# A change to a kernel

A Trainium2 kernel in Tile for eight cores. Each change is traced through the code before it is run; then its result is given, and at the end why.

## The inputs

From the reference program:

~~~python
D_MODEL = 1024
BATCH = 1
SEQ = 1024
DEPTH = 1
CHUNK = 128
SG_HEADS = 8
SG_WIDTH = D_MODEL
SG_HEAD_DIM = SG_WIDTH // SG_HEADS
CV_WIDTH = D_MODEL
CV_K = 31
FFN_DIM = 2816
FFN_K = 3
EPS = 1e-6
IN_COLS = 2 * SG_WIDTH + 2 * CV_WIDTH + 2 * D_MODEL
kernel_name = "hybrid_gmlp_conformer_convffn_encoder"
_drawn_inputs = setup_float32
def setup_float32(seed: int = 0) -> dict:
    key = jax.random.key(0)
    ks = jax.random.split(key, 20)
    f32 = jnp.float32
    L, D = DEPTH, D_MODEL
    def nrm(k, shape, scale):
        return jax.random.normal(k, shape, f32) * scale
    return {
        "x": jax.random.normal(ks[0], (BATCH, SEQ, D), f32),
        "norm1_g": 1.0 + nrm(ks[1], (L, D), 0.02),
        "w_in": nrm(ks[2], (L, D, IN_COLS), D ** -0.5),
        "sg_ln_g": 1.0 + nrm(ks[3], (L, SG_WIDTH), 0.02),
        "sg_ln_b": nrm(ks[4], (L, SG_WIDTH), 0.02),
        "sg_w": nrm(ks[5], (L, SG_HEADS, CHUNK, CHUNK), CHUNK ** -0.5),
        "sg_b": 1.0 + nrm(ks[6], (L, SG_HEADS, CHUNK), 0.1),
        "w_a_out": nrm(ks[7], (L, SG_WIDTH, D), SG_WIDTH ** -0.5),
        "cv_dw_w": nrm(ks[8], (L, CV_K, CV_WIDTH), CV_K ** -0.5),
        "cv_dw_b": nrm(ks[9], (L, CV_WIDTH), 0.02),
        "cv_ln_g": 1.0 + nrm(ks[10], (L, CV_WIDTH), 0.02),
        "cv_ln_b": nrm(ks[11], (L, CV_WIDTH), 0.02),
        "w_b_out": nrm(ks[12], (L, CV_WIDTH, D), CV_WIDTH ** -0.5),
        "w_o": nrm(ks[13], (L, D, D), D ** -0.5),
        "norm2_g": 1.0 + nrm(ks[14], (L, D), 0.02),
        "w_up": nrm(ks[15], (L, D, 2 * FFN_DIM), D ** -0.5),
        "ffn_dw_w": nrm(ks[16], (L, FFN_K, FFN_DIM), FFN_K ** -0.5),
        "ffn_dw_b": nrm(ks[17], (L, FFN_DIM), 0.02),
        "w_down": nrm(ks[18], (L, FFN_DIM, D), FFN_DIM ** -0.5),
        "final_g": 1.0 + nrm(ks[19], (D,), 0.02),
    }
def setup_float32(seed=0):
    import zlib
    import numpy as np
    out = dict(_drawn_inputs(seed))
    spreads = {}
    factors = {'norm1_g': 3.482,
     'sg_ln_g': 8.0,
     'sg_ln_b': 8.0,
     'cv_dw_b': 18.937,
     'cv_ln_g': 62.352,
     'cv_ln_b': 64.0,
     'norm2_g': 12.288,
     'ffn_dw_b': 16.894,
     'final_g': 8.047,
     'sg_b': 3.819}
    for name, (base, spread) in spreads.items():
        noise = np.random.default_rng([zlib.crc32(name.encode()), seed]).standard_normal(out[name].shape)
        drawn = base * np.exp(spread * noise) if base else spread * noise
        out[name] = __import__('jax').numpy.asarray(drawn.astype(out[name].dtype))
    for name, factor in factors.items():
        out[name] = (out[name] * factor).astype(out[name].dtype)
    return out
def setup_inputs():
    return {k: jnp.asarray(v).astype(jnp.bfloat16) for k, v in setup_float32(0).items()}
~~~

## The kernel

This version passes the check below.

~~~python
from contextlib import ExitStack
import concourse.bass as bass
import concourse.tile as tile
from concourse import mybir
from concourse.masks import make_identity
from concourse.replica_groups import get_cc_xor_peer_info
BF = mybir.dt.bfloat16
F32 = mybir.dt.float32
ACT = mybir.ActivationFunctionType
OP = mybir.AluOpType
ALL = ("core_a", "core_b", "hbm")
GROUPS = [list(range(8))]
P = 128
EPS = 1e-6
MB = [128, 128, 96]
def input_shard_spec():
    return {
        "cv_dw_w": (None, None, ALL),
        "cv_dw_b": (None, ALL),
        "ffn_dw_w": (None, None, ALL),
        "ffn_dw_b": (None, ALL),
        "x": (None, ALL, None),
    }
def kernel(tc: tile.TileContext, ins: dict, outs: list) -> None:
    nc = tc.nc
    out = outs[0]
    V, A, G, PE, SP = nc.vector, nc.scalar, nc.gpsimd, nc.tensor, nc.sync
    pid = SP.partition_id()
    with ExitStack() as ctx:
        sb = ctx.enter_context(tc.sbuf_pool(name="sb", bufs=1))
        ov = ctx.enter_context(tc.sbuf_pool(name="ov", bufs=1))
        rot = ctx.enter_context(tc.sbuf_pool(name="rot", bufs=2))
        ps = ctx.enter_context(tc.psum_pool(name="ps", bufs=6))
        pst = ctx.enter_context(tc.psum_pool(name="pst", bufs=2))
        ET = mybir.EngineType
        ctx.enter_context(tc.manual_schedule(engines={ET.PE, ET.Activation, ET.DVE, ET.SP, ET.Pool}))
        def after(dma, ins):
            tc.add_manual_dep(
                dma.ins,
                ins.ins.name,
                mybir.DependencyInfo(mybir.DependencyClass.Sync, mybir.DependencyReason.DATA),
                reason="pace",
            )
        def T(shape, dt, name):
            return sb.tile(list(shape), dt, name=name)
        def O(shape, dt, name, kb):
            return ov.tile(list(shape), dt, name=name, offset=int(kb * 1024))
        def MM(shape=(P, 512)):
            return ps.tile(list(shape), F32, tag="mm", name="mm")
        def TP():
            return pst.tile([P, 4, P], BF, tag="tp", name="tp")
        nrecv = T([P, 8, 1024], BF, "nrecv")
        uvrecv = T([P, 8, 256], BF, "uvrecv")
        grecv = T([P, 8, 256], BF, "grecv")
        crecv = T([P, 8, P], BF, "crecv")
        srecv = T([P, 8, 2], F32, "srecv")
        rrow = T([1, 8, 2, P], BF, "rrow")
        arecv = [T([P, 8, P], BF, f"arecv{b}") for b in range(3)]
        recvs = [nrecv, uvrecv, grecv, crecv, srecv, rrow, *arecv]
        w_in = ins["w_in"]
        xo = T([P, 1024], BF, "xo")
        SP.dma_start(out=xo[:], in_=ins["x"][0])
        g1 = T([P, 8], BF, "g1")
        SP.dma_start(out=g1[:], in_=ins["norm1_g"][0].rearrange("(k p) -> p k", p=P))
        win_ag = O([P, 8, 2, P], BF, "win_ag", 0)
        win_uv = O([P, 8, 256], BF, "win_uv", 4)
        win_gg = O([P, 8, 256], BF, "win_gg", 8)
        def wslice(c0, n, k0, k1):
            return w_in[0, k0 * P : k1 * P, bass.ds(pid * n + c0, n)].rearrange("(k p) c -> p k c", p=P)
        for k0 in (0, 4):
            for gi, c0 in ((1, 3072), (0, 2048)):
                SP.dma_start(out=win_ag[:, k0 : k0 + 4, gi, :], in_=wslice(c0, 128, k0, k0 + 4))
        taps = T([32, P], BF, "taps")
        G.memset(taps[:], 0.0)
        SP.dma_start(out=taps[0:31, :], in_=ins["cv_dw_w"][0])
        cvb = T([P, 1], BF, "cvb")
        SP.dma_start(out=cvb[:], in_=ins["cv_dw_b"].rearrange("o c -> c o"))
        warm = T([P, 512], BF, "warm")
        V.memset(warm[:], 0.0)
        wact = T([P, 1], F32, "wact")
        V.memset(wact[:], 0.0)
        A.activation(wact[:], wact[:], ACT.Gelu_apprx_tanh)
        ident = T([P, P], BF, "ident")
        make_identity(nc, ident[:])
        mhalf = T([P, 1], F32, "mhalf")
        G.memset(mhalf[:], -0.5)
        ones = T([P, P], BF, "ones")
        G.memset(ones[:], 1.0)
        identf = T([P, P], F32, "identf")
        V.tensor_copy(identf[:], ident[:])
        onesf = T([P, P], F32, "onesf")
        G.memset(onesf[:], 1.0)
        hT = O([P, 1056], BF, "hT", 26.5)
        G.memset(hT[:, 0:15], 0.0)
        G.memset(hT[:, 1039:1056], 0.0)
        def warmup(n):
            pm = MM()
            for _ in range(n):
                PE.matmul(pm[:], warm[:, 0:P], warm[:], start=True, stop=True)
        PIECES = [(0, 1), (1, 2), (2, 4), (4, 6), (6, 8)]
        nsems = 2 * len(PIECES) + 1 + 4 + 3 + 8
        with tc.collective(replica_groups=GROUPS, shared_outs=[t[:] for t in recvs], sems=nsems) as cc:
            sems = list(cc.sems)
            def send(dst, src, **kw):
                s = sems.pop()
                n = cc.remote_dma_broadcast_einops(dst, src, remote_sem=s, **kw)
                cc.wait_inc(s, n, acquire=[dst])
            def a2a(dst, src):
                send(dst, src, rearrange="R p S f -> S p R f")
            def ag(dst, src):
                send(dst, src, repeat="R p f -> S p R f")
            def rstd(ssq, n):
                t = rot.tile([P, 1], F32, name="rs_t")
                if n == 2:
                    G.tensor_scalar(t[:], ssq[:, 0:1], ssq[:, 1:2], EPS, OP.add, OP.add)
                else:
                    G.tensor_scalar(t[:], ssq[:, 0:1], EPS, None, OP.add)
                r = rot.tile([P, 1], F32, name="rs_r")
                G.tensor_tensor(r[:], t[:], mhalf[:], OP.pow)
                return r
            def sumsq(src, dst):
                junk = rot.tile([P, 512], BF, name="junk")
                A.activation(junk[:], src, ACT.Square, scale=1.0 / 32, accum_out=dst)
            nsend = T([P, 8, P], BF, "nsend")
            nfl = nsend[:].rearrange("p a b -> p (a b)")
            def transposes(src, h):
                tp = TP()
                for k in range(4):
                    PE.transpose(tp[:, k, :], src[:, (h * 4 + k) * P : (h * 4 + k + 1) * P], ident[:])
                return tp
            def send_T(src, g, k0, k1):
                tp = TP()
                for k in range(k0, k1):
                    PE.transpose(tp[:, k - k0, :], src[:, k * P : (k + 1) * P], ident[:])
                e = V.tensor_tensor(
                    nsend[:, k0:k1, :],
                    tp[:, 0 : k1 - k0, :],
                    g[:, k0:k1].unsqueeze(2).to_broadcast([P, k1 - k0, P]),
                    OP.mult,
                )
                sl = slice(k0 * P, k1 * P)
                ag(nrecv[:, :, sl], nfl[:, sl])
                return e
            def send_row(r, dst):
                pr = MM((1, P))
                PE.matmul(pr[:], r[:], identf[:], start=True, stop=True)
                rs = rot.tile([1, 2, P], BF, name="rs_row")
                V.tensor_copy(rs[:, 0, :], pr[:])
                V.tensor_tensor(rs[:, 1, :], pr[:], rs[:, 0, :], OP.subtract)
                ag(dst[:].rearrange("o r a t -> o r (a t)"), rs[:].rearrange("o a t -> o (a t)"))
            Rb = T([P, 1024], F32, "Rb")
            def bcast_row(row):
                for t in range(2):
                    pr = MM()
                    for a in range(2):
                        m = PE.matmul(
                            pr[:].rearrange("p (r t) -> p r t", r=4),
                            ones[0:1, :],
                            row[:, t * 4 : (t + 1) * 4, a, :],
                            start=(a == 0),
                            stop=(a == 1),
                        )
                    A.copy(Rb[:, t * 512 : (t + 1) * 512], pr[:])
                return m
            nr = nrecv[:].rearrange("p r (k t) -> p r k t", k=8)
            warmup(10)
            ss1 = T([P, 2], F32, "ss1")
            sumsq(xo[:, 0:512], ss1[:, 0:1])
            junkv = rot.tile([P, 512], BF, name="junk")
            V.scalar_tensor_tensor(
                junkv[:], xo[:, 512:1024], 1.0 / 1024, xo[:, 512:1024], OP.mult, OP.mult, accum_out=ss1[:, 1:2]
            )
            r1 = rstd(ss1, 2)
            nn = T([P, 1024], BF, "nn")
            V.tensor_scalar(nn[:, 0:512], xo[:, 0:512], r1[:], None, OP.mult)
            A.activation(nn[:, 512:1024], xo[:, 512:1024], ACT.Copy, scale=r1[:])
            first_ev = [send_T(nn, g1, *p) for p in PIECES][0]
            for k0 in (0, 4):
                d = SP.dma_start(out=win_uv[:, k0 : k0 + 4, :], in_=wslice(0, 256, k0, k0 + 4))
                if k0 == 0:
                    after(d, first_ev)
            wsc = MM((P, 4, 8))
            for b in range(4):
                for j in range(4):
                    PE.matmul(
                        wsc[32 * j : 32 * j + 32, b, :],
                        taps[:, 32 * b : 32 * b + 32],
                        ident[0:32, 8 * j : 8 * j + 8],
                        start=True,
                        stop=True,
                        tile_position=(0, 32 * j),
                    )
            e4 = T([P, 32], BF, "e4")
            for j in range(4):
                G.tensor_copy(e4[32 * j : 32 * j + 32, :], ident[32 * j : 32 * j + 32, 32 * j : 32 * j + 32])
            cw = T([P, 32, 32], BF, "cw")
            V.scalar_tensor_tensor(
                cw[:],
                e4[:].unsqueeze(1).to_broadcast([P, 32, 32]),
                0.5,
                wsc[:].rearrange("p b i -> p (b i)").unsqueeze(2).to_broadcast([P, 32, 32]),
                OP.mult,
                OP.mult,
            )
            warmup(1)
            agmm = []
            acc = {(gi, t): MM() for t in range(2) for gi in (1, 0)}
            for k in range(8):
                for (gi, t), pm in acc.items():
                    m = PE.matmul(
                        pm[:].rearrange("p (r t) -> p r t", r=4),
                        win_ag[:, k, gi, :],
                        nr[:, t * 4 : (t + 1) * 4, k, :],
                        start=(k == 0),
                        stop=(k == 7),
                    )
                    agmm.append(m)
            for k0 in (0, 4):
                d = SP.dma_start(out=win_gg[:, k0 : k0 + 4, :], in_=wslice(4096, 256, k0, k0 + 4))
                if k0 == 0:
                    after(d, agmm[0])
            sgw = O([P, 8, P], BF, "sgw", 20.5)
            SP.dma_start(out=sgw[:], in_=ins["sg_w"][0].rearrange("h i j -> i h j"))
            sgb = T([P, 8], BF, "sgb")
            SP.dma_start(out=sgb[:], in_=ins["sg_b"][0].rearrange("h i -> i h"))
            gB, bB = O([P, 1024], BF, "gB", 22.5), O([P, 1024], BF, "bB", 24.5)
            SP.dma_start(out=gB[:], in_=ins["sg_ln_g"].broadcast_to([P, 1024]))
            SP.dma_start(out=bB[:], in_=ins["sg_ln_b"].broadcast_to([P, 1024]))
            cg, cb, g2 = (T([P, 8], BF, n) for n in ("cg", "cb", "g2"))
            for t, n in ((cg, "cv_ln_g"), (cb, "cv_ln_b"), (g2, "norm2_g")):
                SP.dma_start(out=t[:], in_=ins[n][0].rearrange("(k p) -> p k", p=P))
            wa, wb, wo = (T([P, 8, 1024], BF, n) for n in ("wa", "wb", "wo"))
            def load_rows(w, name):
                v = ins[name][0].rearrange("(r p) c -> p r c", p=P)
                first = None
                for r in range(8):
                    for i in range(2):
                        sl = slice(i * 512, (i + 1) * 512)
                        d = SP.dma_start(out=w[:, r, sl], in_=v[:, r, sl])
                        first = first or d
                return first
            X = O([P, 4, 1032], BF, "X", 12)
            for t in range(2):
                tg = rot.tile([P, 512], BF, name="tg")
                A.activation(tg[:], acc[1, t][:], ACT.Tanh, scale=0.5)
                V.scalar_tensor_tensor(
                    hT[:, 15 + t * 512 : 15 + (t + 1) * 512], tg[:], 1.0, acc[0, t][:], OP.add, OP.mult
                )
            for j in range(4):
                for b in range(4):
                    (SP if b % 2 else G).dma_start(
                        out=X[32 * j : 32 * j + 32, b, 0:1031],
                        in_=hT[32 * b : 32 * b + 32, 8 * j : 8 * j + 1031],
                    )
            load_rows(wa, "w_a_out")
            load_rows(wb, "w_b_out")
            load_rows(wo, "w_o")
            wup = T([P, 8, 704], BF, "wup")
            for k0 in range(0, 8, 2):
                for i in range(2):
                    SP.dma_start(
                        out=wup[:, k0 : k0 + 2, i * 352 : (i + 1) * 352],
                        in_=ins["w_up"][0, k0 * P : (k0 + 2) * P, bass.ds(pid * 352 + i * 2816, 352)].rearrange(
                            "(k p) c -> p k c", p=P
                        ),
                    )
            fw, fb = T([P, 3, 3], BF, "fw"), T([P, 3], BF, "fb")
            G.memset(fw[:, 2, :], 0.0)
            G.memset(fb[:, 2:3], 0.0)
            for b in range(3):
                m = MB[b]
                SP.dma_start(out=fw[:m, b, :], in_=ins["ffn_dw_w"][0, :, b * P : b * P + m].rearrange("k c -> c k"))
                SP.dma_start(out=fb[:m, b : b + 1], in_=ins["ffn_dw_b"][:, b * P : b * P + m].rearrange("o c -> c o"))
            fg = T([P, 1024], BF, "fg")
            SP.dma_start(out=fg[:], in_=ins["final_g"][:].unsqueeze(0).broadcast_to([P, 1024]))
            wd = [T([P, 8, 1024], BF, "wd0"), wa, None]
            wdv = ins["w_down"][0].rearrange("(r f) c -> f r c", r=8)
            def load_wd(b):
                ds = []
                for r in range(8):
                    d = SP.dma_start(out=wd[b][: MB[b], r, :], in_=wdv[b * P : b * P + MB[b], r, :])
                    ds.append(d)
                return ds[0]
            wsT = O([P, 8, P], BF, "wsT", 28.75)
            for h in range(2):
                tp = TP()
                for k in range(4):
                    PE.transpose(tp[:, k, :], sgw[:, h * 4 + k, :], ident[:])
                V.tensor_copy(wsT[:, h * 4 : h * 4 + 4, :], tp[:])
            g2f = T([P, 8], F32, "g2f")
            V.tensor_copy(g2f[:], g2[:])
            fwf, fbf = T([P, 3, 3], F32, "fwf"), T([P, 3], F32, "fbf")
            sgbf = T([P, 8], F32, "sgbf")
            V.tensor_copy(sgbf[:], sgb[:])
            cgh, cbh = T([P, 8], F32, "cgh"), T([P, 8], F32, "cbh")
            V.tensor_scalar(cgh[:], cg[:], 0.5, None, OP.mult)
            V.tensor_scalar(cbh[:], cb[:], 0.5, None, OP.mult)
            def natural(w, c):
                pm = MM((P, 256))
                for k in range(8):
                    PE.matmul(pm[:], nr[:, c, k, :], w[:, k, :], start=(k == 0), stop=(k == 7))
                return pm
            uvsend = O([P, 8, 256], BF, "uvsend", 30.75)
            for c in range(8):
                A.activation(uvsend[:, c, :], natural(win_uv, c)[:], ACT.Gelu_apprx_tanh)
            a2a(uvrecv[:], uvsend[:])
            csend, csq = T([P, 8, P], BF, "csend"), T([P, 8, P], BF, "csq")
            for t in range(2):
                pc = MM()
                for i in range(8):
                    for b in range(4):
                        PE.matmul(
                            pc[32 * b : 32 * b + 32, :],
                            cw[:, b * 8 + i, :],
                            X[:, b, i + t * 512 : i + t * 512 + 512],
                            start=(i == 0),
                            stop=(i == 7),
                            tile_position=(0, 32 * b),
                        )
                sl = slice(t * 4, t * 4 + 4)
                pv = pc[:].rearrange("p (s t) -> p s t", s=4)
                A.activation(csend[:, sl, :], pv, ACT.Identity, bias=cvb[:, 0:1])
                V.tensor_tensor(csq[:, sl, :], csend[:, sl, :], csend[:, sl, :], OP.mult)
            a2a(crecv[:], csend[:])
            gsend = T([P, 8, 256], BF, "gsend")
            def gate(c):
                A.activation(gsend[:, c, :], natural(win_gg, c)[:], ACT.Tanh, scale=0.5)
            gate(0)
            pstat = MM((P, 8, 2))
            for s in range(8):
                PE.matmul(pstat[:, s, 0:1], csend[:, s, :], ones[:, 0:1], start=True, stop=True)
                PE.matmul(pstat[:, s, 1:2], csq[:, s, :], ones[:, 0:1], start=True, stop=True)
            ssend = T([P, 8, 2], F32, "ssend")
            V.tensor_copy(ssend[:], pstat[:])
            a2a(srecv[:], ssend[:])
            gate(1)
            gate(2)
            gate(3)
            st, mv = T([P, 2, 6], F32, "st"), T([P, 2], F32, "mv")
            vr = uvrecv[:].rearrange("p a b -> p (a b)")
            for i in range(2):
                V.bn_stats(st[:, i, :], vr[:, 1024 + i * 512 : 1536 + i * 512])
            V.bn_aggr(mv[:], st[:])
            rv = rstd(mv[:, 1:2], 1)
            vn = T([P, 1024], BF, "vn")
            V.tensor_scalar(vn[:], vr[:, 1024:2048], mv[:, 0:1], rv[:], OP.subtract, OP.mult)
            V.tensor_tensor(vn[:], vn[:], gB[:], OP.mult)
            V.tensor_tensor(vn[:], vn[:], bB[:], OP.add)
            gate(4)
            gate(5)
            sgu = T([P, 1024], BF, "sgu")
            pmx = []
            for i in range(2):
                pm = MM()
                for j in range(4):
                    h = i * 4 + j
                    PE.matmul(
                        pm[:, j * P : (j + 1) * P], wsT[:, h, :], vn[:, h * P : (h + 1) * P], start=True, stop=True
                    )
                pmx.append(pm)
            tot, sm = T([P, 2], F32, "tot"), T([P, 4], F32, "sm")
            V.tensor_reduce(tot[:], srecv[:].rearrange("p r f -> p f r"), mybir.AxisListType.X, OP.add)
            V.tensor_scalar(sm[:, 0:2], tot[:], 1.0 / 1024, None, OP.mult)
            V.tensor_tensor(sm[:, 2:3], sm[:, 0:1], sm[:, 0:1], OP.mult)
            V.tensor_tensor(sm[:, 3:4], sm[:, 1:2], sm[:, 2:3], OP.subtract)
            V.tensor_scalar(sm[:, 3:4], sm[:, 3:4], 0.0, None, OP.max)
            rc = rstd(sm[:, 3:4], 1)
            for h in range(8):
                if h == 3:
                    dgs = T([P, 2, P], F32, "dgs")
                    V.tensor_scalar(dgs[:, 0, :], identf[:], rc[:], None, OP.mult)
                    V.tensor_scalar(dgs[:, 1, :], dgs[:, 0, :], sm[:, 0:1], None, OP.mult)
                sl = slice(h * P, (h + 1) * P)
                V.scalar_tensor_tensor(
                    sgu[:, sl], pmx[h // 4][:, (h % 4) * P : (h % 4 + 1) * P], sgbf[:, h : h + 1], vr[:, sl], OP.add, OP.mult
                )
            gate(6)
            gate(7)
            a2a(grecv[:], gsend[:])
            def evac(tp, dst, h, eng=V):
                if eng is A:
                    A.copy(dst[:, h * 4 : h * 4 + 4, :], tp[:])
                else:
                    V.tensor_copy(dst[:, h * 4 : h * 4 + 4, :], tp[:])
            sguT = T([P, 8, P], BF, "sguT")
            evac(transposes(sgu, 0), sguT, 0, A)
            pb = MM((P, 2, P))
            PE.matmul(pb[:], onesf[:], dgs[:], start=True, stop=True)
            rb = T([P, 2, P], BF, "rb")
            V.tensor_copy(rb[:], pb[:])
            evac(transposes(sgu, 1), sguT, 1, A)
            wd[2] = O([P, 8, 1024], BF, "wd2", 0)
            def gated(pm, i, first, dst):
                V.scalar_tensor_tensor(
                    dst.rearrange("p (r c) -> p r c", r=2),
                    grecv[:, first + i * 2 : first + (i + 1) * 2, :],
                    1.0,
                    pm[:].rearrange("p (r c) -> p r c", r=2),
                    OP.add,
                    OP.mult,
                )
            pya = [MM(), MM()]
            for i, h in ((0, 0), (1, 0), (0, 1), (1, 1)):
                for r in range(h * 4, h * 4 + 4):
                    PE.matmul(
                        pya[i][:], sguT[:, r, :], wa[:, r, i * 512 : (i + 1) * 512], start=(r == 0), stop=(r == 7)
                    )
            cn, ct, cy = (O([P, 8, P], BF, n, kb) for n, kb in (("cn", 26.5), ("ct", 28.75), ("cy", 30.75)))
            sT = csq
            m1 = O([P, 1024], F32, "m1", 20.5)
            mg = vn
            mT = sguT
            for q in range(2):
                sl = slice(q * 4, q * 4 + 4)
                V.tensor_tensor(cn[:, sl, :], crecv[:, sl, :], rb[:, 0:1, :].to_broadcast([P, 4, P]), OP.mult)
                V.tensor_tensor(cn[:, sl, :], cn[:, sl, :], rb[:, 1:2, :].to_broadcast([P, 4, P]), OP.subtract)
                for r in range(q * 4, q * 4 + 4):
                    A.activation(ct[:, r, :], cn[:, r, :], ACT.Tanh, bias=cbh[:, r : r + 1], scale=cgh[:, r : r + 1])
                    G.tensor_scalar(cy[:, r, :], cn[:, r, :], cgh[:, r : r + 1], cbh[:, r : r + 1], OP.mult, OP.add)
            for q in range(2):
                for r in range(q * 4, q * 4 + 4, 2):
                    V.scalar_tensor_tensor(
                        sT[:, r : r + 2, :], ct[:, r : r + 2, :], 1.0, cy[:, r : r + 2, :], OP.add, OP.mult
                    )
                gated(pya[q], q, 0, m1[:, q * 512 : (q + 1) * 512])
            pyb = [MM(), MM()]
            pho = [MM(), MM()]
            def wb_mm(i, r0, r1):
                for r in range(r0, r1):
                    PE.matmul(
                        pyb[i][:], sT[:, r, :], wb[:, r, i * 512 : (i + 1) * 512], start=(r == 0), stop=(r == 7)
                    )
            def wo_mm(i, r0, r1):
                for r in range(r0, r1):
                    PE.matmul(
                        pho[i][:], mT[:, r, :], wo[:, r, i * 512 : (i + 1) * 512], start=(r == 0), stop=(r == 7)
                    )
            def merge(i):
                sl = slice(i * 512, (i + 1) * 512)
                m2 = rot.tile([P, 512], F32, name="f4", bufs=4)
                gated(pyb[i], i, 4, m2[:])
                V.tensor_tensor(mg[:, sl], m2[:], m1[:, sl], OP.add)
            wb_mm(0, 0, 8)
            merge(0)
            wb_mm(1, 0, 6)
            evac(transposes(mg, 0), mT, 0, A)
            wb_mm(1, 6, 8)
            merge(1)
            wo_mm(0, 0, 4)
            wo_mm(1, 0, 3)
            evac(transposes(mg, 1), mT, 1, A)
            wo_mm(1, 3, 4)
            wo_mm(0, 4, 8)
            hh = O([P, 1024], F32, "hh", 26.5)
            hb = sgu
            ss2 = T([P, 2], F32, "ss2")
            halves = [slice(i * 512, (i + 1) * 512) for i in range(2)]
            def hq(q):
                sl = slice(q * 256, (q + 1) * 256)
                V.scalar_tensor_tensor(
                    hb[:, sl], pho[q // 2][:, (q % 2) * 256 : (q % 2 + 1) * 256], 0.5, xo[:, sl], OP.mult, OP.add
                )
            hq(0)
            hq(1)
            wo_mm(1, 4, 7)
            send_T(hb, g2f, 0, 1)
            send_T(hb, g2f, 1, 2)
            wo_mm(1, 7, 8)
            hq(2)
            send_T(hb, g2f, 2, 4)
            hq(3)
            send_T(hb, g2f, 4, 6)
            send_T(hb, g2f, 6, 8)
            for i in range(2):
                V.scalar_tensor_tensor(hh[:, halves[i]], pho[i][:], 0.5, xo[:, halves[i]], OP.mult, OP.add)
                sumsq(hh[:, halves[i]], ss2[:, i : i + 1])
            r2 = rstd(ss2, 2)
            r2k = T([P, 1], F32, "r2k")
            G.tensor_copy(r2k[:], r2[:])
            warmup(1)
            V.tensor_copy(fwf[:], fw[:])
            V.tensor_copy(fbf[:], fb[:])
            def up(accs, c0, ks, hook=None):
                for k in ks:
                    for (b, t), pm in accs.items():
                        m = MB[b]
                        PE.matmul(
                            pm[:m].rearrange("p (r t) -> p r t", r=4),
                            wup[:, k, c0 + b * P : c0 + b * P + m],
                            nr[:, t * 4 : (t + 1) * 4, k, :],
                            start=(k == 0),
                            stop=(k == 7),
                        )
            gT = [O([P, 1026], BF, f"gT{b}", 34.75 + 2.25 * b) for b in range(3)]
            for b in range(3):
                G.memset(gT[b][:, 0:1], 0.0)
                G.memset(gT[b][:, 1025:1026], 0.0)
            def gate_out(accs):
                for (b, t), pm in accs.items():
                    m = MB[b]
                    sl = slice(t * 512, (t + 1) * 512)
                    V.tensor_tensor(gT[b][:m, 1 + t * 512 : 1 + (t + 1) * 512], pm[:m], Rb[:m, sl], OP.mult)
            g01 = {(b, t): MM() for b in range(2) for t in range(2)}
            up(g01, 0, range(0, 2))
            send_row(r2k, rrow)
            up(g01, 0, range(2, 6))
            mm = bcast_row(rrow)
            after(load_wd(0), mm)
            load_wd(1)
            load_wd(2)
            up(g01, 0, range(6, 8))
            gate_out(g01)
            asends = [rot.tile([P, 8, P], BF, name="asend", bufs=3) for b in range(3)]
            def conv_val(b, t):
                m = MB[b]
                o = t * 512
                ac = rot.tile([P, 512], F32, name="f4", bufs=4)
                A.activation(
                    ac[:m],
                    gT[b][:m, 1 + o : 513 + o],
                    ACT.Identity,
                    bias=fbf[:m, b : b + 1],
                    scale=fwf[:m, b, 1:2],
                )
                V.scalar_tensor_tensor(ac[:m], gT[b][:m, o : 512 + o], fwf[:m, b, 0:1], ac[:m], OP.mult, OP.add)
                V.scalar_tensor_tensor(ac[:m], gT[b][:m, 2 + o : 514 + o], fwf[:m, b, 2:3], ac[:m], OP.mult, OP.add)
                ge = rot.tile([P, 512], BF, name="tg")
                A.activation(ge[:m], ac[:m], ACT.Gelu_apprx_tanh)
                pv = {(b, t): MM()}
                up(pv, 352, range(8))
                V.tensor_tensor(
                    asends[b][:m, t * 4 : (t + 1) * 4, :],
                    ge[:m].rearrange("p (s t) -> p s t", s=4),
                    pv[b, t][:m].rearrange("p (s t) -> p s t", s=4),
                    OP.mult,
                )
            conv_val(0, 0)
            conv_val(0, 1)
            a2a(arecv[0][:], asends[0][:])
            g2t = {(2, t): MM() for t in range(2)}
            up(g2t, 0, range(8))
            gate_out(g2t)
            for b in (1, 2):
                for t in range(2):
                    conv_val(b, t)
                a2a(arecv[b][: MB[b]], asends[b][: MB[b]])
            py = [MM(), MM()]
            for b in range(3):
                m = MB[b]
                for i in range(2):
                    for r in range(8):
                        PE.matmul(
                            py[i][:],
                            arecv[b][:m, r, :],
                            wd[b][:m, r, i * 512 : (i + 1) * 512],
                            start=(b == 0 and r == 0),
                            stop=(b == 2 and r == 7),
                        )
            ss3 = T([P, 4], F32, "ss3")
            hf = m1
            pieces = [(0, 0, 512), (1, 512, 768), (1, 768, 1024)]
            for j, (i, c0, c1) in enumerate(pieces):
                V.scalar_tensor_tensor(
                    hh[:, c0:c1], py[i][:, c0 - i * 512 : c1 - i * 512], r2k[:], hh[:, c0:c1], OP.mult, OP.add
                )
                junk = rot.tile([P, 512], BF, name="junk")
                A.activation(
                    junk[:, 0 : c1 - c0], hh[:, c0:c1], ACT.Square, scale=1.0 / 32, accum_out=ss3[:, j : j + 1]
                )
                if i == 0:
                    V.tensor_tensor(hf[:, c0:c1], hh[:, c0:c1], fg[:, c0:c1], OP.mult)
            s01 = rot.tile([P, 1], F32, name="rs_t")
            G.tensor_tensor(s01[:], ss3[:, 0:1], ss3[:, 1:2], OP.add)
            G.tensor_tensor(ss3[:, 3:4], s01[:], ss3[:, 2:3], OP.add)
            r3 = rstd(ss3[:, 3:4], 1)
            V.tensor_tensor(hf[:, 512:1024], hh[:, 512:1024], fg[:, 512:1024], OP.mult)
            V.tensor_scalar(nfl[:, halves[0]], hf[:, halves[0]], r3[:], None, OP.mult)
            A.activation(nfl[:, halves[1]], hf[:, halves[1]], ACT.Copy, scale=r3[:])
            fsem = [[sems.pop() for _ in range(4)] for _ in range(2)]
            for arm in tc.SwitchCoreId([ET.Pool]):
                rank = arm.logical % 8
                peers = [get_cc_xor_peer_info(arm.logical - rank + r, r, node_id_4=arm.node_id_4) for r in range(1, 8)]
                for i in range(2):
                    if rank:
                        me = peers[rank - 1]
                        cc.remote_dma(
                            nrecv[:, rank, halves[i]],
                            nfl[:, halves[i]],
                            remote_sem=fsem[i][rank // 2],
                            pid=me.peer_pid,
                            routing_id=me.peer_routing_id,
                            dma_engine_mask=me.peer_dma_mask,
                        )
                    else:
                        for j in range(4):
                            rs = [r for r in (2 * j, 2 * j + 1) if r]
                            n = sum(bin(peers[r - 1].peer_dma_mask).count("1") for r in rs)
                            cc.wait_inc(fsem[i][j], n, acquire=[nrecv[:, rs[0] : rs[-1] + 1, halves[i]]])
            for i in range(2):
                sl = halves[i]
                SP.dma_start(out=out[0, 0:P, sl], in_=nfl[:, sl])
            for i, rs in ((0, (1, 2)), (0, (2, 4)), (0, (4, 6)), (0, (6, 8)), (1, (1, 2)), (1, (2, 4)), (1, (4, 6)), (1, (6, 8))):
                SP.dma_start(
                    out=out[0, rs[0] * P : rs[1] * P, halves[i]].rearrange("(r p) d -> p r d", p=P),
                    in_=nrecv[:, rs[0] : rs[1], halves[i]],
                )
~~~

## The check

Each version is built for the chip and then run in the instruction-level simulator with its race detector on. The run must end, and the outputs must be finite and agree with the reference within bounds. A version can fail by a data race, a semaphore race, a deadlock, NaN or inf, wrong values, a read of memory that it has not written, or a refusal by the build. The simulator fills memory that was never written with NaN and refuses most reads of bytes that still belong to an earlier tile. Tile gives a tile its slot at its first write; tiles of one tag take their slots in the order in which the code first writes them, while other ready work may be reordered; a deadlock over slots is found when the kernel is built. The race detector takes semaphore waits and drains, with what follows from them, as order. Queue order serves between TensorE's matmuls and transposes, except in the row-tile case below; on another engine it does not order a compute instruction's write after an earlier compute instruction's read, whatever the distance. It also counts as data races, when nothing orders them, two engines on one PSUM bank and 32-partition quadrant, reads included; two matmuls from different row tiles of one tiling mode into one bank and quadrant; and two Pool instructions in which different Q7 cores both read or both write the same 16 partitions, the cores being counted from each operand's start partition. A wait on an engine's compute instruction covers its earlier compute instructions. Most reads of SBUF or PSUM bytes last written under another tensor's name are refused, padding included.

## Change 1, to the kernel above

~~~diff
--- before.py
+++ after.py
@@ -241,7 +241,7 @@
                 return first
             X = O([P, 4, 1032], BF, "X", 12)
             for t in range(2):
-                tg = rot.tile([P, 512], BF, name="tg")
+                tg = rot.tile([P, 512], BF, name="tg", bufs=4)
                 A.activation(tg[:], acc[1, t][:], ACT.Tanh, scale=0.5)
                 V.scalar_tensor_tensor(
                     hT[:, 15 + t * 512 : 15 + (t + 1) * 512], tg[:], 1.0, acc[0, t][:], OP.add, OP.mult
@@ -506,12 +506,36 @@
             up(g01, 0, range(2, 6))
             mm = bcast_row(rrow)
             after(load_wd(0), mm)
+            load_wd(2)
             load_wd(1)
-            load_wd(2)
             up(g01, 0, range(6, 8))
             gate_out(g01)
             asends = [rot.tile([P, 8, P], BF, name="asend", bufs=3) for b in range(3)]
-            def conv_val(b, t):
+            w2 = wup[:].rearrange("p k (two c) -> p k two c", two=2)
+            pA = [MM(), MM()]
+            for t in range(2):
+                for k in range(8):
+                    PE.matmul(
+                        pA[t][:].rearrange("p (r t) -> p r t", r=4),
+                        w2[:, k, :, 256:320],
+                        nr[:, t * 4 : (t + 1) * 4, k, :],
+                        start=(k == 0),
+                        stop=(k == 7),
+                    )
+            pB = MM()
+            for k in range(8):
+                for j in range(4):
+                    gv, t = divmod(j, 2)
+                    PE.matmul(
+                        pB[32 * j : 32 * j + 32].rearrange("p (r t) -> p r t", r=4),
+                        w2[:, k, gv, 320:352],
+                        nr[:, t * 4 : (t + 1) * 4, k, :],
+                        start=(k == 0),
+                        stop=(k == 7),
+                        tile_position=(0, 32 * j),
+                    )
+            ges = {}
+            def conv(b, t):
                 m = MB[b]
                 o = t * 512
                 ac = rot.tile([P, 512], F32, name="f4", bufs=4)
@@ -524,28 +548,43 @@
                 )
                 V.scalar_tensor_tensor(ac[:m], gT[b][:m, o : 512 + o], fwf[:m, b, 0:1], ac[:m], OP.mult, OP.add)
                 V.scalar_tensor_tensor(ac[:m], gT[b][:m, 2 + o : 514 + o], fwf[:m, b, 2:3], ac[:m], OP.mult, OP.add)
-                ge = rot.tile([P, 512], BF, name="tg")
+                ge = rot.tile([P, 512], BF, name="tg", bufs=4)
                 A.activation(ge[:m], ac[:m], ACT.Gelu_apprx_tanh)
+                ges[b, t] = ge
+            def times_val(b, t, rows, pv):
+                V.tensor_tensor(
+                    asends[b][rows, t * 4 : (t + 1) * 4, :],
+                    ges[b, t][rows].rearrange("p (s t) -> p s t", s=4),
+                    pv.rearrange("p (s t) -> p s t", s=4),
+                    OP.mult,
+                )
+            def value(b, t):
                 pv = {(b, t): MM()}
                 up(pv, 352, range(8))
+                times_val(b, t, slice(0, P), pv[b, t][:])
+            conv(0, 0)
+            conv(0, 1)
+            for t in range(2):
+                sl = slice(t * 512, (t + 1) * 512)
+                dst = slice(1 + t * 512, 1 + (t + 1) * 512)
+                V.tensor_tensor(gT[2][0:64, dst], pA[t][0:64], Rb[0:64, sl], OP.mult)
                 V.tensor_tensor(
-                    asends[b][:m, t * 4 : (t + 1) * 4, :],
-                    ge[:m].rearrange("p (s t) -> p s t", s=4),
-                    pv[b, t][:m].rearrange("p (s t) -> p s t", s=4),
-                    OP.mult,
-                )
-            conv_val(0, 0)
-            conv_val(0, 1)
+                    gT[2][64:96, dst], pB[32 * t : 32 * t + 32], Rb[32 * t : 32 * t + 32, sl], OP.mult
+                )
+            for t in range(2):
+                value(0, t)
             a2a(arecv[0][:], asends[0][:])
-            g2t = {(2, t): MM() for t in range(2)}
-            up(g2t, 0, range(8))
-            gate_out(g2t)
-            for b in (1, 2):
-                for t in range(2):
-                    conv_val(b, t)
-                a2a(arecv[b][: MB[b]], asends[b][: MB[b]])
+            for t in range(2):
+                conv(2, t)
+                times_val(2, t, slice(0, 64), pA[t][64:128])
+                times_val(2, t, slice(64, 96), pB[64 + 32 * t : 96 + 32 * t])
+            a2a(arecv[2][:96], asends[2][:96])
+            for t in range(2):
+                conv(1, t)
+                value(1, t)
+            a2a(arecv[1][:], asends[1][:])
             py = [MM(), MM()]
-            for b in range(3):
+            for b in (0, 2, 1):
                 m = MB[b]
                 for i in range(2):
                     for r in range(8):
@@ -554,7 +593,7 @@
                             arecv[b][:m, r, :],
                             wd[b][:m, r, i * 512 : (i + 1) * 512],
                             start=(b == 0 and r == 0),
-                            stop=(b == 2 and r == 7),
+                            stop=(b == 1 and r == 7),
                         )
             ss3 = T([P, 4], F32, "ss3")
             hf = m1
~~~

### Trace

1. Hunks in order.
 - (a) The early `tg` gets `bufs=4`; pool `rot`, tag `tg`, [128,512] bf16, 1 KiB per slot.
 - (b) `load_wd(2)` moves before `load_wd(1)`; tiles `wd2` (overlay at 0) and `wa`, SP queue.
 - (c) `w2` views `wup`; new PSUM tiles `pA[0]`, `pA[1]` and `pB` (tag `mm`, 6 slots) are filled by PE, `pB` with column tiles.
 - (d) `conv_val` splits into `conv`, `times_val`, `value`; `ge` gets `bufs=4` and lives in `ges`.
 - (e) `gT[2]` and `asends[2]` are built from `pA` and `pB`, with partition shifts; `g2t` disappears.
 - (f) Sends now run 0, 2, 1; the `py` loop runs `(0, 2, 1)` and stop moves to `b == 1`.

2. Space for (a) and (d): `tg` grows by 2 x 1024 bytes. The total is near the limit, so bytes per partition are added, with small tiles taken as multiples of 32.
 - Receive tiles: 16384+4096+4096+2048+64+4096+6144 = 36928.
 - `xo` to `onesf`: 2048+2944, giving 41920.
 - `nsend`, `Rb`, `ss1`, `nn`, `e4`, `cw`: 52256. `sgb`, `cg`, `cb`, `g2`: 52384.
 - `wa`, `wb`, `wo` (49152) and `wup` (11264): 112800. `fw`, `fb`, `fg`, `wd0`: 131296.
 - Small fp32 tables 224: 131520. `csend`, `csq`, `gsend`, `ssend`, `st`, `mv`: 139872.
 - `vn`, `sgu`, `tot`, `sm`, `dgs`, `sguT`, `rb`, `ss2`, `r2k`, `ss3`: 147712.
 - `ov` ends with `gT2` at 39.25 KiB + 2052 bytes, about 42272: 189984.
 - `rot`: 128 + junk 2048 + `rs_row` 1024 + `tg` 4096 + `f4` 8192 + `asend` 6144 = 21632.

 The sum is 211616. The Trainium skill's SBUF page gives 224 KiB active less 16 KiB of descriptor scratch, about 208 KiB. It fits by about 1,200 bytes. Unseen library allocations leave this close, but the printed tiles fit.

3. Hunk (b). Does `wd2` overwrite something live? It covers bytes 0 to 16 KiB: `win_ag`, `win_uv`, `win_gg` and part of `X`. Their last readers are `agmm`, `natural(win_uv, c)`, `gate(7)` and the `cw` matmuls, all earlier than `bcast_row` in PE order. `wa` was last read by the `pya` matmuls. Neither load depends on the other, so the swap only changes arrival order. The `after(load_wd(0), mm)` line stays.

4. Indices of `w2`. `wup` has 704 columns: 0..351 gate, 352..703 value. `w2[:, k, :, 256:320]` is [128,2,64]: gate columns 256..319, then value columns 608..671. So `pA[t]` rows 0..63 hold gate, rows 64..127 the matching value. `w2[:, k, gv, 320:352]` gives the remaining 32 columns. `divmod(j, 2)`: j=0 gate t0, j=1 gate t1, j=2 value t0, j=3 value t1. Block 2 is 64+32 = 96 = `MB[2]`. The first trip (k=0) starts, k=7 stops; `nr[:, t * 4 : (t + 1) * 4, k, :]` has 512 columns, one bank.

5. Is a two-dimensional free pattern legal as the stationary operand? The skill's SBUF page describes an operand as a start address with step/num pairs for later dims, so step 352 count 2, step 1 count 64 is expressible, and 352 fits 16 bits. Partition dim is one row. 128 columns match 128 output partitions. No rule shown forbids it; a builder check cannot be seen.

6. `pB`'s accumulation: four groups are open at once in one bank. Output `pB[32 * j : 32 * j + 32]` at `tile_position=(0, 32 * j)` has M=32, one quadrant each. By the PSUM page the zero region is the bank times the written quadrants, so each k=0 start clears only its own quadrant. k=1, j=0 adds onto j=0's data. All use row tile 0 with K=128, so column tiles in one bank may overlap in time. This closes.

7. PSUM slots, PE order. `g01` takes a,b,c,d; `send_row` e; `bcast_row` f, then e once V has finished its two reads. `pA[0]`, `pA[1]` take slots released by A's copies to `Rb`; `pB` takes one released by `gate_out(g01)`. `value(0,0)` and `value(0,1)` take two more from `g01`, `value(1,0)` the sixth. `value(1,1)` needs `times_val(0,0)`, and `py` needs later ones.

 V order: `gate_out(g01)`, conv(0,*) arithmetic, the four `gT[2]` products, the two value(0,*) products, conv(2,*) and its products, conv(1,*) and its products. The V products before value(0,*) need only `pA` and `pB`, which PE finishes without waiting on them. The products for block 2 need no further PE work. So `value(1,1)`'s slot is freed by V work that depends only on earlier PE work. No cycle.

8. `tg` slots: conv order 0,0 / 0,1 / 2,0 / 2,1 / 1,0 / 1,1. The first four live `ge` tiles take four slots once the two early ones are freed. `conv(1, 0)` waits for `times_val` on (0,0), earlier on V. In-order A reaches `conv(2, 0)` needing `gT[2]`, which V makes after conv(0,*), whose A inputs are already issued. `f4` has 4 slots and each `ac` dies at its Gelu. This closes too.

9. Are the new VectorE operands legal? `gT[2][64:96, dst]` reads `pB[32*t:32*t+32]` in PSUM and `Rb[32*t:32*t+32]` in SBUF: one PSUM input, starts on multiples of 32, 32 rows. `times_val(2, t, slice(0, 64), pA[t][64:128])` has SBUF input at 0 and PSUM input at 64. `slice(64, 96)` pairs `ges` at 64 with `pB` at 64 or 96, 32 rows. The vector page's refusal compares the start partitions of SBUF inputs, and its hang needs two SBUF tensor inputs; each instruction here has one SBUF and one PSUM input. Different quadrants between input and output only make the instruction held. Accepted on what the skill states.

10. Is using `Rb` rows 32t for output rows 64..95 right in value? `bcast_row` multiplies `ones[0:1, :]` by the row, so all 128 rows of `Rb` are equal. Columns `sl` select the tokens of t. Correct.

11. Who writes what `conv(2, t)` reads? `gT[2]` rows 0..95: rows 0..63 from `pA`, 64..95 from `pB`, columns 1..1024 for both t before `conv(2, 0)`. Columns 0 and 1025 come from the Pool memsets. `conv(2, 0)` reads `2 + o : 514 + o`, including column 513, written by t=1, before. `ges` rows 0..95 are written under `[:m]`. `asends[2]` rows 0..95 for slots 0..7 are complete before `a2a(arecv[2][:96], asends[2][:96])`. Blocks 0 and 1 use `up(pv, 352, ...)`: columns 352..479 and 480..607, correct.

12. Bank sharing: V reads `pB[0:32]`; j=1..3 of k=7 write other quadrants. The PSUM page states different quadrants do not collide, and Tile's own tracking only orders more. `pA` is complete before V reads it. ScalarE touches no PSUM in this stretch after the `Rb` copies.

13. Semaphores: sends number 10 pieces, 1 row, 4 early exchanges, 3 `arecv`, 8 final: 26 = `nsems`. Every core pops in the same order, and each wait names its own semaphore and `dst`.

14. `py`: start at b=0,r=0, stop at b=1,r=7. Block 2 contributes K=96 rows in the middle; it starts at partition 0 and accumulates in queue order. `arecv[b][:m]` and `wd[b][:m]` keep matching indices 0, 2, 1, so the sum is the same up to rounding.

15. Forecast: no failure follows from the printed lines. The riskiest new access is `pA`'s paired stationary pattern with its value half read at partitions 64..127; `OP.mult` with one PSUM and one SBUF input and the 64+64 split at `256:320` close it. Remaining doubt lies in the space margin of about 1,200 bytes and unseen builder checks. A pass is expected.

Verdict before the run: it passes the check (chance of passing: 79 in 100).

### Result

The version was refused by the build.

~~~text
AssertionError: matmul: the stationary operand (lhsT) lowers to [[5632, 128], [352, 2], [1, 64]], which must be a [K, M] pattern with exactly one free dimension (got 3 dims including the partition dim); slice or rearrange lhsT so its free dims merge (the compiler back end: "RHS AP can only have one free dimension")
~~~

## Why change 1 failed

Another version passed the same check. Against the failing version:

~~~diff
--- before.py
+++ after.py
@@ -423,6 +423,10 @@
                         sT[:, r : r + 2, :], ct[:, r : r + 2, :], 1.0, cy[:, r : r + 2, :], OP.add, OP.mult
                     )
                 gated(pya[q], q, 0, m1[:, q * 512 : (q + 1) * 512])
+            w2 = wup[:].rearrange("p k (two c) -> p k two c", two=2)
+            w2a = O([P, 8, 2, 64], BF, "w2a", 32.75)
+            for gv in range(2):
+                G.tensor_copy(w2a[:, :, gv, :], w2[:, :, gv, 256:320])
             pyb = [MM(), MM()]
             pho = [MM(), MM()]
             def wb_mm(i, r0, r1):
@@ -511,13 +515,12 @@
             up(g01, 0, range(6, 8))
             gate_out(g01)
             asends = [rot.tile([P, 8, P], BF, name="asend", bufs=3) for b in range(3)]
-            w2 = wup[:].rearrange("p k (two c) -> p k two c", two=2)
             pA = [MM(), MM()]
             for t in range(2):
                 for k in range(8):
                     PE.matmul(
                         pA[t][:].rearrange("p (r t) -> p r t", r=4),
-                        w2[:, k, :, 256:320],
+                        w2a[:, k, :, :].rearrange("p a b -> p (a b)"),
                         nr[:, t * 4 : (t + 1) * 4, k, :],
                         start=(k == 0),
                         stop=(k == 7),
~~~

The builder refuses the stationary operand of the `pA` matmuls, `w2[:, k, :, 256:320]`. `wup` is [128, 8, 704], so one partition row holds 8 x 704 = 5632 elements. The view `"p k (two c) -> p k two c"` with `two=2` gives `two` a step of 704 / 2 = 352. Fixing `k` and slicing 64 columns leaves `[[5632, 128], [352, 2], [1, 64]]`. The two free dims would merge only if the outer step equalled 64; it is 352, so two free dims remain. The message states the rule: lhsT must be a [K, M] pattern with exactly one free dimension. The Trainium skill's pages describe general operand patterns.

The slice `w2[:, k, gv, 320:352]` for `pB` has an integer `gv`, hence one free dim of 32 and is not the pattern named.

The repair copies both 64-column groups with `G.tensor_copy(w2a[:, :, gv, :], w2[:, :, gv, 256:320])` into a contiguous tile. `w2a[:, k, :, :]` has steps 64 and 1, so `rearrange("p a b -> p (a b)")` merges it to 128 columns. This cures the refusal: the same weights, in the same order, reach the array as one run.

On a chip. The build refuses this version, so no program exists and nothing reaches a chip.

The trace in hindsight. Step 5 went wrong. It asked exactly the right question, then closed it with "step 352 count 2, step 1 count 64 is expressible", carrying the general operand description of the SBUF page over to the stationary operand. "No rule shown forbids it" closed the step on an absence. The printed lines gave a sign: every lhsT of the passing kernel, such as `wup[:, k, c0 + b * P : c0 + b * P + m]` or `sguT[:, r, :]`, has one free dim, and only moving operands and outputs carry more. The exact limit itself is a builder rule that the message states.

Step 15 named this stationary pattern as the riskiest access, then closed it with "`OP.mult` with one PSUM and one SBUF input" and the 64+64 split, neither of which says how many free dims an lhsT may have. Step 9 also misstates when a VectorE instruction is held: by the vector page each operand's start quadrant is compared with the one last read or written in that memory, not an input with its output. That slip plays no part in the refusal. Step 2 adds up to 211616 as printed, and the message does not concern space. Step 7's release order for the `mm` slots is not run in the failing version, though the other version, which keeps those lines, passed.

To carry over. When a change slices a stationary matmul operand through a split view, write out its [step, count] pairs and check that the free dims merge into one; a pattern accepted as a moving operand or output does not settle it for lhsT.
